# A change to a kernel

A Trainium2 kernel in raw Bass. Each change is traced through the code before it is run; then its result is given, and at the end why.

## The inputs

From the reference program:

~~~python
D_MODEL = 1024
BATCH = 1
SEQ = 512
DEPTH = 2
N_MIXERS = 2
RMS_EPS = 1e-6
LN_EPS = 1e-5
CHUNK = 128
A_WIDTH = 2 * D_MODEL
A_GROUPS = 8
A_GROUP_DIM = A_WIDTH // A_GROUPS
B_WIDTH = 3 * D_MODEL // 2
B_HEADS = 12
B_HEAD_DIM = B_WIDTH // B_HEADS
CONV_WIDTH = 4
RG_C = 8.0
N_A_LAYERS = (DEPTH + 1) // 2
N_B_LAYERS = DEPTH // 2
DEPTH_2 = 1
N_MEM = 256
EPS = 1e-6
FOX_HEADS = 8
FOX_HEAD_DIM = 64
FOX_WIDTH = FOX_HEADS * FOX_HEAD_DIM
Q_BLOCK = 128
GDN_HEADS = 4
GDN_HEAD_DIM = 128
GDN_WIDTH = GDN_HEADS * GDN_HEAD_DIM
CHUNK_2 = 64
MIX_WIDTH = FOX_WIDTH + GDN_WIDTH
IN_PROJ_SIZES = (FOX_WIDTH, FOX_WIDTH, FOX_WIDTH, FOX_HEADS,
                 GDN_WIDTH, GDN_WIDTH, GDN_WIDTH, GDN_WIDTH, GDN_HEADS, GDN_HEADS)
IN_PROJ_WIDTH = sum(IN_PROJ_SIZES)
SPLIT_POINTS = tuple(np.cumsum(IN_PROJ_SIZES)[:-1].tolist())
MEM_HEADS = 4
MEM_HEAD_DIM = D_MODEL // MEM_HEADS
D_FF = 2816
FFN_RESIDUAL_WEIGHT = 0.5
_drawn_inputs = setup_inputs
def setup_inputs(seed=0):
    out = dict(first_inputs(seed))
    for name, value in second_inputs(seed + 1).items():
        if name != "x":
            out[name + "_2"] = value
    return out
def setup_inputs(seed=0):
    import zlib
    import numpy as np
    out = dict(_drawn_inputs(seed))
    spreads = {}
    factors = {'a_ln_w': 3.056,
     'a_ln_b': 7.842,
     'b_gate_a_b': 8.0,
     'b_gate_x_b': 8.0,
     'ffn1_pre_norm_2': 3.209,
     'ffn1_post_norm_2': 4.552,
     'gdn_out_norm_2': 5.106,
     'mix_post_norm_2': 4.205,
     'mem_pre_norm_2': 4.91,
     'mem_kv_norm_2': 3.409,
     'mem_post_norm_2': 17.773,
     'ffn2_pre_norm_2': 87.209,
     'ffn2_post_norm_2': 158.943}
    for name, (base, spread) in spreads.items():
        noise = np.random.default_rng([zlib.crc32(name.encode()), seed]).standard_normal(out[name].shape)
        drawn = base * np.exp(spread * noise) if base else spread * noise
        out[name] = __import__('jax').numpy.asarray(drawn.astype(out[name].dtype))
    for name, factor in factors.items():
        out[name] = (out[name] * factor).astype(out[name].dtype)
    return out
~~~

## The kernel

This version passes the check below. Parts that the changes do not touch are left out, as marked.

~~~python
from contextlib import ExitStack
import numpy as np
import concourse.bass as bass
from concourse import mybir
F32 = mybir.dt.float32
F32R = mybir.dt.float32r
I32 = mybir.dt.int32
ALU = mybir.AluOpType
ACT = mybir.ActivationFunctionType
AX = mybir.AxisListType
P = 128
SEQ = 512
TOK = SEQ // P
D = 1024
KD = D // P
# ... lines 16 to 19 left out
KB = BW // P
FF = 2816
KF = FF // P
FOXH, FOXD = 8, 64
# ... lines 24 to 26 left out
MEM = 256
KM = MEM // P
MH, MHD = 4, 256
RMS_EPS = 1e-6
# ... lines 31 to 33 left out
SLOT = (0, 6, 12, 17)
# ... lines 35 to 42 left out
VEC = {}
# ... lines 44 to 50 left out
        self.name, self.rounds, self.tiles = name, rounds, tiles
# ... lines 52 to 55 left out
PHASES = [
# ... lines 57 to 63 left out
PH = {ph.name: ph for ph in PHASES}
def number(phases):
    base = 0
    for ph in phases:
# ... lines 68 to 87 stand in the diff
        eng.sem_inc(passed, 1)
def _members(kind, *parts):
    return [(f"{name}_{kind}", n) for name, n in parts]
STATS = ("s0", 1), ("s1", 1), ("s2", 1), ("s2b", 1), ("m", 1), ("f1", 1), ("s3", 1), ("mx", 1), ("s4", 1), ("mo", 1), ("s5", 1), ("f2", 1)
SPLITS = ("s0", KD), ("s1", KD), ("s2", KD), ("m", KD), ("s3", KD), ("m2", KD), ("s4", KD), ("s5", KD)
SQUARES = ("s0", KD), ("s1", KD), ("s2", 2 * KD), ("m", KD), ("s3", KD), ("s4", KD), ("s5", KD)
# ... lines 94 to 100 stand in the diff
    *(_members(kind, *FFNS) for kind in ("tg", "tu", "y", "yh", "yl")),
    _members("sg", *FFNS[1:]), _members("neg", ("lam", 1), ("rows", 1)), _members("exp", ("lam", 1), ("rows", 1)),
    *(_members(kind, ("gl", 2 * GH), ("go", GH)) for kind in ("sq", "sums", "diags", "spread", "scaled")),
    *([(f"b_{b}", n * KB), (f"g_{g}", n * 3 * GH)] for b, g, n in (("xb", "xb", 1), ("xc0", "c0", 1), ("taps", "taps", 2), ("xc", "conv", 1))),
    *(_members(kind, ("fx", FOXH * TOK), ("ma", MH * TOK)) for kind in ("s", "nm", "e", "p", "t", "pt")),
# ... lines 106 to 109 left out
class Sems:
    def __init__(self, nc, ctx):
        self.nc, self.ctx, self.made, self.key, self.start = nc, ctx, {}, {}, {}
        for members in SHARED:
            total = 0
# ... lines 115 to 122 left out
    def due(self, name, value):
        return self(name), value + self.start.get(name, 0)
class Chain:
    def __init__(self, eng, sem):
        self.eng, self.sem, self.at, self.n = eng, sem, 0, 0
    def __call__(self, instruction):
        instruction.then_inc(self.sem, 1)
        self.at = self.at + 1
# ... lines 131 to 134 left out
def build(nc, dram, out, phases=PHASES, dump=None):
# ... lines 136 to 138 left out
    with ctx:
# ... lines 140 to 142 left out
        X = place("residual", 0, [KD, SEQ])
        XH = place("x_hi", 16, [KD, SEQ], F32R)
        XL = place("x_lo", 32, [KD, SEQ], F32R)
        F = place("branch_out", 32, [KD, SEQ])
        YAT = 48
        RAW = place("raw_weights", 144, [2, RMAX, P])
        WH = place("weights_hi", 166, [RMAX, P], F32R)
        WL = place("weights_lo", 177, [RMAX, P], F32R)
        T = place("temps", 188, [7, SEQ])
        RB = place("rms_rows", 202, [SEQ])
        IDENT = place("ident", 204, [P])
        ONES = place("ones", 204.5, [P])
        V_ = place("vecs", 205, [NVEC])
        SM = place("small_cols", 206.5, [64])
        SC = place("scratch_cols", 206.75, [128])
        assert NVEC * 4 <= 1536
        def vec(name, k=0):
            return V_[:, bass.ds(VEC[name] + k, 1)] if not isinstance(k, int) else V_[:, VEC[name] + k:VEC[name] + k + 1]
        PS = [ctx.enter_context(nc.psum_tensor(f"bank{i}", [P, SEQ], F32))[:, :] for i in range(8)]
        S = Sems(nc, ctx)
        due = S.due
        units_ready, units_used = S("units_ready"), S("units_used")
        def wait(eng, sem, value):
            wait_alone(eng, sem, value, S("scalar_passed") if eng is nc.scalar else S("gpsimd_passed"))
        A_X = place("a_x", YAT, [KD, SEQ])
# ... lines 168 to 184 left out
        def sp_loads(sp):
            for ph in phases:
                src = dram[ph.name]
                def body(r, parity, pair, ph=ph, src=src):
                    if isinstance(r, int) and ph.base + r == 0:
                        at = 0
                        for j, n in enumerate(ph.units):
                            sp.dma_start(RAW[:, 0, at:at + n, :].rearrange("p t n -> p (t n)"), src[0][:, at * P:(at + n) * P]).then_inc(S(f"raw_first{j}"), 16)
                            at += n
                        return
                    if not (isinstance(r, int) and ph.base + r < 2):
                        sp.wait_ge(units_ready, 4 * (ph.base - 1) + 4 * r)
                    sp.dma_start(RAW[:, parity, 0:ph.tiles, :].rearrange("p t n -> p (t n)"), src[r]).then_inc(S(f"raw{parity}"), 16)
                rounds(sp, ph, body)
        def split_unit(pool, ph, r, j, parity):
            n, at = ph.units[j], sum(ph.units[:j])
# ... lines 201 to 226 left out
                def body(r, parity, pair, ph=ph, after_first=after_first):
                    very_first = isinstance(r, int) and ph.base + r == 0
                    if not very_first:
                        loaded(pool, ph, parity, pair)
                    for j in range(4):
                        if very_first:
                            pool.wait_ge(*due(f"raw_first{j}", 16))
                        split_unit(pool, ph, r, j, parity)
                    if first(r) and after_first:
                        after_first()
                rounds(pool, ph, body)
        def feature_tile(pe, ph, r, js, ps, xh, xl, ready=None):
            k, last_k = 0, sum(ph.units[j] for j in js) - 1
            for j in js:
                pe.wait_ge(units_ready, ph.used(r, j))
                for t in range(ph.units[j]):
                    if ready:
                        ready(k)
                    wh, wl = WH[:, SLOT[j] + t, :], WL[:, SLOT[j] + t, :]
# ... lines 246 to 250 left out
        def tile_pair(pe, ph, banks, xh, xl, ready):
            for k in range(KD):
                ready(k)
                for i in range(2):
# ... lines 255 to 257 left out
                    wh, wl = WH[:, SLOT[j] + t, :], WL[:, SLOT[j] + t, :]
# ... lines 259 to 264 left out
        def token_tiles(pe, ph, r, parity, banks, xh, xl, ready=None, free=None):
            for j in range(4):
# ... lines 267 to 270 left out
                wh = WH[:, SLOT[j]:SLOT[j] + 4, :].rearrange("p t n -> p (t n)")
                wl = WL[:, SLOT[j]:SLOT[j] + 4, :].rearrange("p t n -> p (t n)")
# ... lines 273 to 283 left out
        def pe_sum(pe, name, acc, ps, count=KD, ntok=TOK):
# ... lines 285 to 288 left out
        def pe_spread(pe, name, diag, ps, n=SEQ):
            pe.wait_ge(*due(f"{name}_diag", 1))
            nc.tensor.matmul(ps[:, 0:n], ONES[:, :], diag, start=True, stop=True).then_inc(S(f"{name}_rows"), 1)
        def inverse_root(step, out_, x, scratch):
            y, z, w = scratch
# ... lines 294 to 310 stand in the diff
                col.unsqueeze(2).to_broadcast([P, n, P]), ALU.mult).then_inc(S(f"{name}_diag"), 1)
        def act_split(act, name, k, parity, src, gain, ready, sq_scales=(None,)):
            ready()
            n = len(sq_scales)
            nc.scalar.activation(XH[:, k, :], src, ACT.Copy, scale=gain).then_inc(S(f"{name}_hi"), 1)
            for q, sc in enumerate(sq_scales):
                if not (isinstance(k, int) and k < 2):
                    wait(act, *due(f"{name}_added", (k - 1) * n))
                kw = {} if sc is None else {"scale": sc}
                nc.scalar.activation(T[:, 2 * q + parity, :], src, ACT.Square, **kw).then_inc(S(f"{name}_sq"), 1)
        def dve_split(dve, name, k, parity, src, gain, accs):
            dve.wait_ge(*due(f"{name}_hi", k + 1))
            nc.vector.scalar_tensor_tensor(out=XL[:, k, :], in0=src, scalar=gain, in1=XH[:, k, :].bitcast(F32), op0=ALU.mult, op1=ALU.subtract).then_inc(S(f"{name}_lo"), 1)
            n = len(accs)
# ... lines 325 to 335 stand in the diff
            nc.scalar.activation(dst, ps[:, 0:n], ACT.Copy).then_inc(S(f"{name}_rb"), 1)
        PV, PU, PO = PH["a_v"], PH["a_ug"], PH["a_out"]
        COL = SM[:, 0:4]
        MV = SM[:, 8:16].rearrange("p (t c) -> p t c", c=2)
        RSTD = SM[:, 16:20]
        def act_setup(act):
            for i in range(4):
                act.dma_start(A_X[:, 2 * i:2 * i + 2, :], dram["x"][:, 2 * i:2 * i + 2, :]).then_inc(S(f"x_in{i}"), 16)
# ... lines 344 to 348 left out
            for k in range(KD):
                act_split(act, "s0", k, k % 2, A_X[:, k, :], vec("norm0", k), lambda: wait(act, *due(f"x_in{k // 2}", 16)))
        def dve_setup(dve, step):
            nc.vector.memset(ONES[:, :], 1.0).then_inc(S("ones"), 1)
# ... lines 353 to 362 stand in the diff
            nc.gpsimd.affine_select(out=IDENT[:, :], in_=IDENT[:, :], compare_op=ALU.not_equal, fill=1.0, base=0,
                                    pattern=[[-1, P]], channel_multiplier=1).then_inc(S("ident"), 1)
# ... lines 365 to 384 left out
            def body(r, parity, pair):
                if parity:
                    if isinstance(r, int):
                        wait(act, *due("s0_diag", 1))
                    wait(act, units_used, PV.used(r, 3))
                    for i in range(TOK):
                        nc.scalar.activation(A_V[:, i, bass.ds(pair * SEQ, SEQ)], PS[i], ACT.Gelu_apprx_tanh, scale=COL[:, i:i + 1]).then_inc(S("a_v_free"), 1)
                    if isinstance(r, int):
                        act_rows(act, "s0", PS[6], RB[:, :])
# ... lines 394 to 396 left out
            def body(r, parity, pair):
                if parity:
                    for i in range(TOK):
                        dve.wait_ge(*due("a_v_free", pair * 4 + (i + 1)))
                        step(nc.vector.bn_stats(BN[:, i, pair, :], A_V[:, i, bass.ds(pair * SEQ, SEQ)]))
# ... lines 402 to 430 left out
            def body(r, parity, pair):
                wait(act, *due("a_tu", r + 1))
                nc.scalar.activation(T[:, 3, :], T[:, 0, :], ACT.Gelu_apprx_tanh).then_inc(S("a_gu"), 1)
                wait(act, *due("a_tg", r + 1))
                nc.scalar.activation(T[:, 4, :], T[:, 1, :], ACT.Tanh, scale=0.5).then_inc(S("a_th"), 1)
                wait(act, *due("a_y", r + 1))
                nc.scalar.activation(A_YH[:, r, :], T[:, 5, :], ACT.Copy).then_inc(S("a_yh"), 1)
# ... lines 438 to 469 left out
            def body(r, parity, pair):
                bank_free(pe, "a_x", r)
                feature_tile(pe, PO, r, range(4), PS[parity], A_YH, A_YL,
                             (lambda k: pe.wait_ge(*due("a_yl", k + 1))) if first(r) else None)
            rounds(pe, PO, body)
        def act_a_out(act):
            wait(act, *due("a_yl", KA))
            act.dma_start(X[:, :, :], dram["x"]).then_inc(S("x_again"), 16)
            rounds(act, PO, lambda r, parity, pair: act_split(
                act, "s1", r, parity, X[:, r, :], vec("norm1", r), lambda: wait(act, *due("a_x", r + 1))))
        def dve_a_out(dve, step):
            dve.wait_ge(*due("x_again", 16))
# ... lines 482 to 489 stand in the diff
        NG = SM[:, 24:32]
        def log1p_exp_neg_abs(dve, step, name, out_, x, e, s2):
# ... lines 492 to 518 left out
            nc.vector.tensor_tensor(NG, V_[:, VEC["normf"]:VEC["normf"] + KD], V_[:, VEC["ffn1_pre"]:VEC["ffn1_pre"] + KD], ALU.mult).then_inc(S("lru_cols"), 1)
# ... lines 520 to 552 left out
        def act_b_in(act):
# ... lines 554 to 579 left out
            def body(r, parity, pair):
# ... lines 581 to 584 left out
                nc.scalar.activation(B_XC[:, parity, :], B_XB[:, parity, XB0:XB0 + SEQ], ACT.Identity,
                                     scale=V_[:, bass.ds(VEC["conv"] + 3 * KB + r, 1)], bias=V_[:, bass.ds(VEC["conv_b"] + r, 1)]).then_inc(S("b_xc0"), 1)
# ... lines 587 to 596 left out
            round_y(last - 1)
            gate_activations(last, 1)
# ... lines 599 to 606 stand in the diff
            def conv(r, parity):
                dve.wait_ge(*due("b_xc0", r + 1))
# ... lines 609 to 670 left out
        def pe_b_out(pe):
            def products(bank, j, ts):
                for t in ts:
                    k = 3 * j + t
                    pe.wait_ge(*due("b_yl", k + 1))
                    wh, wl = WH[:, SLOT[j] + t, :], WL[:, SLOT[j] + t, :]
# ... lines 677 to 699 left out
        def act_b_out(act):
            rounds(act, PBO, lambda r, parity, pair: act_split(
                act, "s2", r, parity, X[:, r, :], NG[:, bass.ds(r, 1)], lambda: wait(act, *due("b_x", r + 1)),
                (None, vec("normf", r))))
        def dve_b_out(dve, step):
            def body(r, parity, pair):
# ... lines 706 to 713 stand in the diff
                if first(r):
                    pe.wait_ge(*due(before_bank[0], before_bank[1]))
                    tile_pair(pe, ph, PS[0:2], XH, XL, lambda k: pe.wait_ge(*due(f"{stat}_lo", k + 1)))
                    after_sum(0)
                    return
                for i, read in enumerate((f"{f}_tg", f"{f}_tu")):
                    bank_free(pe, read, r)
                    feature_tile(pe, ph, r, (2 * i, 2 * i + 1), PS[2 * parity + i], XH, XL)
                    if isinstance(r, int) and r == 1 and i == 0:
                        after_sum(1)
# ... lines 724 to 726 left out
            def body(r, parity, pair):
                wait(act, *due(f"{f}_tg", r + 1))
                nc.scalar.activation(T[:, 2, :], T[:, 0, :], ACT.Silu).then_inc(S(f"{f}_sg"), 1)
                wait(act, *due(f"{f}_y", r + 1))
                nc.scalar.activation(Y_H[:, r, :], T[:, 3, :], ACT.Copy).then_inc(S(f"{f}_yh"), 1)
# ... lines 732 to 734 left out
            def body(r, parity, pair):
                dve.wait_ge(units_used, ph.used(r, 1))
                nc.vector.tensor_tensor(T[:, 0, :], PS[2 * parity], RB[:, :], ALU.mult).then_inc(S(f"{f}_tg"), 1)
                dve.wait_ge(units_used, ph.used(r, 3))
                nc.vector.tensor_tensor(T[:, 1, :], PS[2 * parity + 1], RB[:, :], ALU.mult).then_inc(S(f"{f}_tu"), 1)
                dve.wait_ge(*due(f"{f}_tu", r + 1))
                dve.wait_ge(*due(f"{f}_sg", r + 1))
                nc.vector.tensor_tensor(T[:, 3, :], T[:, 1, :], T[:, 2, :], ALU.mult).then_inc(S(f"{f}_y"), 1)
                dve.wait_ge(*due(f"{f}_yh", r + 1))
                nc.vector.tensor_tensor(Y_L[:, r, :], T[:, 3, :], Y_H[:, r, :].bitcast(F32), ALU.subtract).then_inc(S(f"{f}_yl"), 1)
            rounds(dve, ph, body)
        def act_branch_tile(act, n, k, parity, src, to=F):
            nc.scalar.activation(to[:, k, :], src, ACT.Copy).then_inc(S(f"{n}_f"), 1)
# ... lines 748 to 760 stand in the diff
                if first(r):
                    pe.wait_ge(*due(f"{f}_tu", PH[f"{f}_up"].rounds))
                bank_free(pe, f"{n}_sq", r)
                feature_tile(pe, ph, r, range(4), PS[parity], Y_H, Y_L,
                             (lambda k: pe.wait_ge(*due(f"{f}_yl", k + 1))) if first(r) else None)
                if after and isinstance(r, int):
                    after(r)
            rounds(pe, ph, body)
        def act_ffn_down(act, f, n, after=None):
            ph = PH[f"{f}_down"]
            def body(r, parity, pair):
                wait(act, units_used, ph.used(r, 3))
                act_branch_tile(act, n, r, parity, PS[parity])
                if after and isinstance(r, int):
                    after(r)
            rounds(act, ph, body)
# ... lines 777 to 790 stand in the diff
        def pool_residuals(pool, n, gain, weight, f):
            for k in POOL_TILES:
                pool.wait_ge(*due(f"{n}_f", k + 1))
                nc.gpsimd.tensor_scalar(f[:, k, :], f[:, k, :], vec(gain, k), weight, ALU.mult, ALU.mult).then_inc(S("pool_scaled"), 1)
            pool.wait_ge(*due(f"{n}_rb", 1))
            pool.wait_ge(*due("pool_scaled", base_of[n] + len(POOL_TILES)))
            for i, k in enumerate(POOL_TILES):
                nc.gpsimd.tensor_tensor(f[:, k, :], f[:, k, :], RB[:, :], ALU.mult).then_inc(S("pool_scaled"), 1)
                pool.wait_ge(*due("pool_scaled", base_of[n] + len(POOL_TILES) + i + 1))
                nc.gpsimd.tensor_tensor(X[:, k, :], f[:, k, :], X[:, k, :], ALU.add).then_inc(S("pool_x"), 1)
        base_of = {"mo": 0, "f2": 2 * len(POOL_TILES)}
        def x_ready(n, k, pooled):
            if not pooled:
                return due(f"{n}_x", k + 1)
# ... lines 805 to 824 stand in the diff
                for q, acc in enumerate((ACC, ACC2)):
                    for t in range(TOK):
                        last = nc.tensor.matmul(PS[7][:, 4 * q + t:4 * q + t + 1], acc[:, t * P:(t + 1) * P], ONES[:, 0:1], start=True, stop=True)
                last.then_inc(S("s2_sum"), 1)
            else:
# ... lines 830 to 851 stand in the diff
        MKT = [(place("mem_k_t_a", 144 + 8, [3, MEM]), 3), (place("mem_k_t_b", 155 + 8, [3, MEM]), 3), (place("mem_k_t_c", YAT + 62.0625, [2, MEM]), 2)]
        MKT = [t[:, i, :] for t, n in MKT for i in range(n)]
# ... lines 854 to 856 left out
        MSQ, MACC, MDIAG, MROW = T[:, 2, :].rearrange("p (a b) -> p a b", b=MEM), T[:, 3, 0:MEM], T[:, 3, MEM:2 * MEM], T[:, 5, 0:MEM]
        MCOL = SM[:, 8:8 + KM]
# ... lines 859 to 878 left out
        def act_mem_norm(act, r):
            if r == 1:
                act_rows(act, "m", PS[4], MROW, n=MEM)
                for k in range(KD):
                    act.wait_ge(*due("m_scaled", k + 1))
# ... lines 884 to 891 stand in the diff
                    nc.vector.scalar_tensor_tensor(out=MK_RAW[:, k, :], in0=MK_RAW[:, k, :], scalar=vec("mem_kv", k), in1=MROW, op0=ALU.mult, op1=ALU.mult).then_inc(S("m_scaled"), 1)
                for k in range(KD):
# ... lines 894 to 897 left out
        def pe_mem_keys(pe):
            def body(r, parity, pair):
                if first(r):
                    pe.wait_ge(*due("m_lo", KD))
                for i in range(2):
                    if not (isinstance(r, int) and r < 2):
                        pe.wait_ge(*due("mk", r * 2 + (i - 3)))
                    feature_tile(pe, PMK, r, (2 * i, 2 * i + 1), key_bank(2 * parity + i), MK_HI, MK_LO)
                if first(r):
                    pe_sum(pe, "f1", ACC, PS[7])
                elif isinstance(r, int) and r == 1:
                    pe_spread(pe, "f1", DIAG, PS[6])
            rounds(pe, PMK, body)
        def act_mem_key(act, k):
            act.wait_ge(units_used, PMK.used(k // 2, 2 * (k % 2) + 1))
            nc.scalar.activation(MKT[k], key_bank(k), ACT.Copy).then_inc(S("mk"), 1)
# ... lines 914 to 920 stand in the diff
                if k < 4:
                    act_mem_key(act, 4 + k)
            act_join(act, "f1", "s3", "mix_pre", before)
        PFV, PFQ, PSM, PGQ, PGZ, PMO = (PH[n] for n in ("fox_v", "fox_qk", "small", "gdn_qkv", "gdn_z", "mix_out"))
        FQ = place("fox_q", YAT, [4, SEQ])
        FK = place("fox_k", YAT + 8, [4, SEQ])
        FV = place("fox_v_rows", YAT + 16, [TOK, SEQ])
        GQKV = place("gdn_qkv_t", YAT + 24, [12, SEQ])
        GZ = place("gdn_z_t", YAT + 48, [GH, SEQ])
# ... lines 930 to 964 left out
        def pe_mix_in(pe):
            def fox_v(r, parity, pair):
# ... lines 967 to 973 stand in the diff
                    pe_spread(pe, "s3", DIAG, PS[6])
            rounds(pe, PFV, fox_v)
            for r in range(2):
                for j in range(4):
# ... lines 978 to 988 stand in the diff
                    feature_tile(pe, PFQ, r, (2 * i, 2 * i + 1), PS[2 * parity + i], XH, XL)
            rounds(pe, PFQ, fox_qk)
        NCONV, NTILES = 3 * GH, 4 * GH
# ... lines 992 to 994 left out
        def pe_mix_half(pe, t, half):
# ... lines 996 to 1005 left out
            for q in range(4):
                k = 4 * half + q
                wh, wl, ps = WH[:, SLOT[j] + q, :], WL[:, SLOT[j] + q, :], PS[5 + t % 2]
# ... lines 1009 to 1023 left out
        def dve_mix_taps(dve, t):
            dve.wait_ge(*due("g_c0", t + 1))
            acc = T[:, 2 + t % 2, :]
            for tap in range(3):
                conv = nc.vector.scalar_tensor_tensor(out=acc, in0=G_XB[t % 2][:, 5 + tap:5 + tap + SEQ], scalar=vec("gconv", NCONV * tap + t), in1=acc, op0=ALU.mult, op1=ALU.add)
# ... lines 1029 to 1032 left out
        def dve_mix_gate(dve, t):
            to, x, name = (GQKV[:, t, :], T[:, 2 + t % 2, :], "g_qkv") if t < NCONV else (GZ[:, t - NCONV, :], T[:, 4 + t % 2, :], "g_zs")
# ... lines 1035 to 1041 left out
        def act_mix_end(act, t):
            if t < NCONV:
                act.wait_ge(*due("g_conv", t + 1))
                nc.scalar.activation(GQKV[:, t, :], T[:, 2 + t % 2, :], ACT.Tanh, scale=0.5).then_inc(S("g_th"), 1)
            else:
                act.wait_ge(*due("g_z", t - NCONV + 1))
                nc.scalar.activation(GZ[:, t - NCONV, :], T[:, 4 + t % 2, :], ACT.Tanh, scale=0.5).then_inc(S("g_th"), 1)
        def act_mix_in(act):
# ... lines 1050 to 1056 stand in the diff
            nc.scalar.activation(SM[64:68, 21:22], V_[64:68, VEC["a_log"]:VEC["a_log"] + 1], ACT.Exp).then_inc(S("a_exp"), 1)
            act_exp_neg(act, "rows", T[:, 4, :])
            act.wait_ge(*due("cols_t", 1))
            nc.scalar.activation(COLS[:, :, 0:100], PS[5].rearrange("p (t c) -> p t c", t=TOK)[:, :, 0:100], ACT.Copy).then_inc(S("cols"), 1)
        def pe_cols(pe):
            pe.wait_ge(*due("rows", 1))
            for i in range(TOK):
# ... lines 1064 to 1075 stand in the diff
            for pad in G_XB:
                step(nc.vector.memset(pad[:, 0:8], 0.0))
            log1p_exp_neg_abs(dve, step, "rows", LP, X_, E_, S2_)
            f, b, g, e = (slice(n, n + 8 if n == 0 else n + GH) for n in (F_ROWS, B_ROWS, G_ROWS, E_ROWS))
            step(nc.vector.scalar_tensor_tensor(out=E_[f, :], in0=X_[f, :], scalar=0.0, in1=LP[f, :], op0=ALU.min, op1=ALU.subtract))
# ... lines 1081 to 1090 left out
            nc.vector.tensor_tensor(R_[e, :].rearrange("p (n c) -> p n c", c=CH), chunks[:, :, CH - 1:CH].to_broadcast([GH, SEQ // CH, CH]), chunks, ALU.subtract).then_inc(S("rows"), 1)
# ... lines 1092 to 1101 left out
        def pe_fox(pe):
            pe.wait_ge(*due("fk", PFQ.rounds))
            for i in range(STEPS + 5):
                h, qt = divmod(i, TOK)
                if i < STEPS:
# ... lines 1107 to 1110 left out
                    n, rows = (qt + 1) * P, slice(64 * (h % 2), 64 * (h % 2) + 64)
# ... lines 1112 to 1330 left out
        def dve_gdn_products(dve, step):
            def decay_exponent(p):
# ... lines 1333 to 1339 stand in the diff
            step(nc.vector.tensor_scalar(NC[:, 0:16], NC[:, 0:16], GD ** -0.5, None, ALU.mult))
            dve_diags(dve, "gl", NC, 0)
# ... lines 1342 to 1546 left out
        def dve_chunks(dve, step):
# ... lines 1548 to 1550 left out
            for p in range(TOK):
# ... lines 1552 to 1561 left out
                    dve.wait_ge(*due("c_o", p - 1))
                nc.vector.tensor_tensor(GVN[:, p % 2, :], GU_[:, p, :], PS[p % 2], ALU.add).then_inc(S("c_vn"), 1)
# ... lines 1564 to 1570 stand in the diff
            dve_diags(dve, "go", cols, 0)
            dve.wait_ge(*due("go_gated", TOK))
            for h in range(GH):
                if h < GH - 1:
                    dve_diags(dve, "go", cols, h + 1)
                dve.wait_ge(*due("go_spread", h + 1))
                nc.vector.scalar_tensor_tensor(out=T[:, 4 + h % 2, :], in0=GO[:, h, :], scalar=vec("out_norm"), in1=PS[4 + h % 2], op0=ALU.mult, op1=ALU.mult).then_inc(S("go_scaled"), 1)
# ... lines 1578 to 1580 left out
        F2 = place("branch_out_2", YAT, [KD, SEQ])
# ... lines 1582 to 1588 left out
        def pe_branch(pe, ph, n, ready=None):
            def body(r, parity, pair):
                for i in range(2):
                    if not (isinstance(r, int) and r < 2):
                        pe.wait_ge(*due(f"{n}_sq", r * 2 + (i - 3)))
                    feature_tile(pe, ph, r, (2 * i, 2 * i + 1), PS[2 * parity + i], XH, XL, ready if first(r) and i == 0 else None)
            rounds(pe, ph, body)
        def act_branch(act, ph, n, to):
            def body(r, parity, pair):
                for i in range(2):
                    wait(act, units_used, ph.used(r, 2 * i + 1))
                    if not (isinstance(r, int) and r == 0):
                        wait(act, *due(f"{n}_added", r * 2 + (i - 1)))
                    nc.scalar.activation(to[:, r * 2 + i, :], PS[2 * parity + i], ACT.Copy).then_inc(S(f"{n}_f"), 1)
                    nc.scalar.activation(T[:, i, :], PS[2 * parity + i], ACT.Square).then_inc(S(f"{n}_sq"), 1)
            rounds(act, ph, body)
# ... lines 1605 to 1617 stand in the diff
            act.wait_ge(*due("mem_in", 32))
            for k in range(KD):
                nc.scalar.activation(MXH[:, k, :], MRAW[:, k, :], ACT.Copy, scale=vec("mem_kv", k)).then_inc(S("m2_hi"), 1)
# ... lines 1621 to 1625 left out
        def pe_mem_kv(pe):
# ... lines 1627 to 1638 left out
            def queries(r, parity, pair):
# ... lines 1640 to 1644 left out
                for i in range(2):
# ... lines 1646 to 1648 left out
                    if isinstance(r, int) and r == 1 and i == 0:
                        pe_spread(pe, "s4", DIAG, PS[6])
            rounds(pe, PMQ, queries)
        def act_mem_kv(act):
            def values(n):
                act.wait_ge(units_used, PMV.used(2 * n + 1, 3))
# ... lines 1655 to 1669 stand in the diff
                    dve.wait_ge(units_used, PMQ.used(r, 2 * i + 1))
                    nc.vector.scalar_tensor_tensor(out=MQ[:, r * 2 + i, :], in0=PS[2 * parity + i], scalar=MHD ** -0.5, in1=RB[:, :], op0=ALU.mult, op1=ALU.mult).then_inc(S("mq"), 1)
# ... lines 1672 to 1748 left out
        full = reached("ffn2_down")
# ... lines 1750 to 1836 left out
        def _(dve):
# ... lines 1838 to 1846 left out
            if reached("ffn1_down"):
                dve_between(dve, step)
# ... lines 1849 to 1855 stand in the diff
                dve_gdn_products(dve, step)
                dve_levels(dve, step)
                dve_chunks(dve, step)
                dve_mem_prepare(dve)
                dve_branch(dve, PMO, "mx")
            if reached("mem_o"):
# ... lines 1862 to 1873 stand in the diff
                dve.wait_ge(*due("f2_rb", 1))
                for k in range(KD):
                    if k not in POOL_TILES:
                        dve_residual(dve, step, "f2", k, "ffn2_post", 0.5, F, True)
# ... lines 1878 to 1890 left out
def layout(i):
# ... lines 1892 to 1908 left out
    FOX, GDN = FOXH * FOXD, GH * GD
    at = np.cumsum([0, FOX, FOX, FOX, FOXH, GDN, GDN, GDN, GDN, GH, GH])
# ... lines 1911 to 1951 left out
~~~

## The check

Each version is built for the chip and then run in the instruction-level simulator with its race detector on. The run must end, and the outputs must be finite and agree with the reference within bounds. A version can fail by a data race, a semaphore race, a deadlock, NaN or inf, wrong values, a read of memory that it has not written, or a refusal by the build. The simulator fills memory that was never written with NaN and refuses most reads of bytes that still belong to an earlier tile.

## Change 1, to the kernel above

~~~diff
--- before.py
+++ after.py
@@ -68,20 +68,24 @@
         ph.base = base
         base += ph.rounds
         assert ph.rounds % 2 == 0
-def rounds(eng, ph, body, step=None):
+def rounds(eng, ph, body, step=None, last_apart=False):
     before = step.n if step else 0
     for parity in range(2):
         body(parity, parity, 0)
     if ph.rounds > 2:
         per_pair = step.n - before if step else 0
-        with eng.Fori(1, ph.rounds // 2) as pair:
-            if per_pair:
-                step.at = pair * per_pair + before
-            for parity in range(2):
-                body(pair * 2 + parity, parity, pair)
+        if ph.rounds // 2 - last_apart > 1:
+            with eng.Fori(1, ph.rounds // 2 - last_apart) as pair:
+                if per_pair:
+                    step.at = pair * per_pair + before
+                for parity in range(2):
+                    body(pair * 2 + parity, parity, pair)
         if step:
             assert step.n == before + 2 * per_pair, "a pair's steps differ from the peeled pair's"
             step.at = step.n = before + per_pair * (ph.rounds // 2)
+        if last_apart:
+            for parity in range(2):
+                body(ph.rounds - 2 + parity, parity, ph.rounds // 2 - 1)
 def wait_alone(eng, sem, value, passed):
     eng.wait_ge(sem, value)
     if not isinstance(value, int):
@@ -94,7 +98,7 @@
 BRANCHES = ("f1", KD), ("mx", KD), ("mo", KD), ("f2", KD)
 FFNS = ("a", KA), ("ffn1", KF), ("ffn2", KF)
 SHARED = [
-    _members("sum", *(s for s in STATS if s[0] != "s2b")), _members("diag", *STATS), _members("rows", *STATS), _members("rb", *STATS),
+    _members("sum", *(s for s in STATS if s[0] != "s2b")), _members("diag", *STATS), _members("rows", *STATS), _members("rb", *(s for s in STATS if s[0] not in ("s2", "f1", "mx"))),
     _members("hi", *SPLITS), _members("lo", *SPLITS), _members("sq", *SQUARES), _members("added", *SQUARES),
     *(_members(kind, *BRANCHES) for kind in ("f", "sq", "added")),
     _members("x", ("f1", KD), ("mx", KD), ("mo", KD - 3), ("f2", KD - 3)),
@@ -294,17 +298,22 @@
             step(nc.vector.tensor_scalar(y.bitcast(I32), x.bitcast(I32), -0.5, float(0x5F3759DF), ALU.mult, ALU.add))
             step(nc.vector.tensor_scalar(w, x, -0.5, None, ALU.mult))
             for i in range(3):
-                step(nc.vector.tensor_tensor(z, y, y, ALU.mult))
-                step(nc.vector.tensor_tensor(z, z, w, ALU.mult))
+                step(nc.vector.tensor_tensor(z, y, w, ALU.mult))
+                step(nc.vector.tensor_tensor(z, z, y, ALU.mult))
                 step(nc.vector.scalar_tensor_tensor(out=out_ if i == 2 else y, in0=z, scalar=1.5, in1=y, op0=ALU.add, op1=ALU.mult))
-        def scratch(n, k=3):
-            return [SC[:, i * 32:i * 32 + n] for i in range(k)]
-        def dve_column(dve, step, name, ps, col, width, eps, n=TOK):
+        def scratch(n):
+            return [PS[7][:, 128:128 + n], SC[:, 0:n], SC[:, 32:32 + n]]
+        def bank_cols(n, i=0):
+            return PS[7][:, 224 + 32 * i:224 + 32 * i + n]
+        def dve_column(dve, step, name, ps, width, eps, n=TOK, col=None):
             dve.wait_ge(*due(f"{name}_sum", 1))
-            x = SC[:, 96:96 + n]
+            x = PS[7][:, 96:96 + n]
             step(nc.vector.tensor_scalar(x, ps, 1.0 / width, eps, ALU.mult, ALU.add))
-            inverse_root(step, col, x, scratch(n))
-        def dve_diag(dve, step, name, col, diag, n=TOK):
+            inverse_root(step, bank_cols(n), x, scratch(n))
+            if col is not None:
+                step(nc.vector.tensor_copy(col, bank_cols(n)))
+        def dve_diag(dve, step, name, diag, n=TOK, at=0):
+            col = bank_cols(n, at)
             nc.vector.tensor_tensor(
                 diag.rearrange("p (a b) -> p a b", b=P),
                 IDENT[:, :].unsqueeze(1).to_broadcast([P, n, P]),
@@ -325,11 +334,13 @@
             for q, acc in enumerate(accs):
                 dve.wait_ge(*due(f"{name}_sq", k * n + (q + 1)))
                 sq = T[:, 2 * q + parity, :]
+                bank, total = acc
                 if first(k):
-                    nc.vector.tensor_copy(acc, sq).then_inc(S(f"{name}_added"), 1)
+                    nc.vector.tensor_copy(bank, sq).then_inc(S(f"{name}_added"), 1)
                 else:
                     dve.wait_ge(*due(f"{name}_added", (k - 1) * n + q + 1))
-                    nc.vector.tensor_tensor(acc, acc, sq, ALU.add).then_inc(S(f"{name}_added"), 1)
+                    to = total if isinstance(k, int) and k == KD - 1 else bank
+                    nc.vector.tensor_tensor(to, bank, sq, ALU.add).then_inc(S(f"{name}_added"), 1)
         ACC, ACC2, DIAG = T[:, 4, :], T[:, 5, :], T[:, 6, :]
         def act_rows(act, name, ps, dst, n=SEQ):
             wait(act, *due(f"{name}_rows", 1))
@@ -353,10 +364,10 @@
             dve.wait_ge(*due("vecs_in", 16))
             for k in range(KD):
                 dve.wait_ge(*due(f"x_in{k // 2}", 16))
-                dve_split(dve, "s0", k, k % 2, A_X[:, k, :], vec("norm0", k), [ACC])
+                dve_split(dve, "s0", k, k % 2, A_X[:, k, :], vec("norm0", k), [(PS[5], ACC)])
             dve.wait_ge(*due("ident", 2))
-            dve_column(dve, step, "s0", PS[7][:, 0:4], COL, D, RMS_EPS)
-            dve_diag(dve, step, "s0", COL, DIAG)
+            dve_column(dve, step, "s0", PS[7][:, 0:4], D, RMS_EPS, col=COL)
+            dve_diag(dve, step, "s0", DIAG)
         def pool_setup(pool):
             nc.gpsimd.memset(IDENT[:, :], 0.0).then_inc(S("ident"), 1)
             pool.wait_ge(*due("ident", 1))
@@ -482,8 +493,8 @@
             def body(r, parity, pair):
                 dve.wait_ge(units_used, PO.used(r, 3))
                 nc.vector.tensor_tensor(X[:, r, :], PS[parity], X[:, r, :], ALU.add).then_inc(S("a_x"), 1)
-                dve_split(dve, "s1", r, parity, X[:, r, :], vec("norm1", r), [ACC])
-            rounds(dve, PO, body)
+                dve_split(dve, "s1", r, parity, X[:, r, :], vec("norm1", r), [(PS[5], ACC)])
+            rounds(dve, PO, body, last_apart=True)
         PB, PBO = PH["b_in"], PH["b_out"]
         LC = place("lru_cols", 207.25, [4, KB])
         N4, P4, HBA, HBX = (LC[:, i, :] for i in range(4))
@@ -599,8 +610,8 @@
             side_and_root(last, 1)
             round_y(last)
         def dve_b_in(dve, step):
-            dve_column(dve, step, "s1", PS[7][:, 0:4], COL, D, RMS_EPS)
-            dve_diag(dve, step, "s1", COL, DIAG)
+            dve_column(dve, step, "s1", PS[7][:, 0:4], D, RMS_EPS)
+            dve_diag(dve, step, "s1", DIAG)
             def side(r, parity):
                 dve.wait_ge(units_used, PB.used(r, 3))
                 nc.vector.tensor_tensor(B_TG[:, parity, :], PS[2 * parity + 1], RB[:, :], ALU.mult).then_inc(S("b_tg"), 1)
@@ -706,8 +717,8 @@
                 dve.wait_ge(units_used, PBO.used(r, 3))
                 nc.vector.tensor_tensor(X[:, r, :], PS[parity], X[:, r, :], ALU.add).then_inc(S("b_x"), 1)
                 dve.wait_ge(*due("b_x", r + 1))
-                dve_split(dve, "s2", r, parity, X[:, r, :], NG[:, bass.ds(r, 1)], [ACC, ACC2])
-            rounds(dve, PBO, body)
+                dve_split(dve, "s2", r, parity, X[:, r, :], NG[:, bass.ds(r, 1)], [(PS[4], ACC), (PS[5], ACC2)])
+            rounds(dve, PBO, body, last_apart=True)
         def pe_ffn_up(pe, f, stat, before_bank, after_sum):
             ph = PH[f"{f}_up"]
             def body(r, parity, pair):
@@ -748,13 +759,16 @@
             if not (isinstance(k, int) and k < 2):
                 wait(act, *due(f"{n}_added", k - 1))
             nc.scalar.activation(T[:, parity, :], src, ACT.Square).then_inc(S(f"{n}_sq"), 1)
+        SUM_BANK = {"f1": 6, "mx": 6, "mo": 5, "f2": 5}
         def dve_branch_tile(dve, n, k, parity):
+            bank = PS[SUM_BANK[n]]
             dve.wait_ge(*due(f"{n}_sq", k + 1))
             if first(k):
-                nc.vector.tensor_copy(ACC, T[:, parity, :]).then_inc(S(f"{n}_added"), 1)
+                nc.vector.tensor_copy(bank, T[:, parity, :]).then_inc(S(f"{n}_added"), 1)
             else:
                 dve.wait_ge(*due(f"{n}_added", k))
-                nc.vector.tensor_tensor(ACC, ACC, T[:, parity, :], ALU.add).then_inc(S(f"{n}_added"), 1)
+                to = ACC if isinstance(k, int) and k == KD - 1 else bank
+                nc.vector.tensor_tensor(to, bank, T[:, parity, :], ALU.add).then_inc(S(f"{n}_added"), 1)
         def pe_ffn_down(pe, f, n, after=None):
             ph = PH[f"{f}_down"]
             def body(r, parity, pair):
@@ -777,14 +791,14 @@
         def dve_ffn_down(dve, step, f, n, after=None):
             def body(r, parity, pair):
                 dve_branch_tile(dve, n, r, parity)
-                if after and isinstance(r, int):
+                if after and isinstance(r, int) and r < 2:
                     after(r)
-            rounds(dve, PH[f"{f}_down"], body)
-            dve_column(dve, step, n, PS[7][:, 0:4], COL, D, RMS_EPS)
-            dve_diag(dve, step, n, COL, DIAG)
+            rounds(dve, PH[f"{f}_down"], body, last_apart=True)
+            dve_column(dve, step, n, PS[7][:, 0:4], D, RMS_EPS)
+            dve_diag(dve, step, n, DIAG)
         def dve_residual(dve, step, n, k, gain, weight, f, pooled=False):
-            t = T[:, 5, :]
-            step(nc.vector.scalar_tensor_tensor(out=t, in0=f[:, k, :], scalar=vec(gain, k), in1=RB[:, :], op0=ALU.mult, op1=ALU.mult))
+            t = PS[7]
+            step(nc.vector.scalar_tensor_tensor(out=t, in0=f[:, k, :], scalar=vec(gain, k), in1=PS[6], op0=ALU.mult, op1=ALU.mult))
             nc.vector.scalar_tensor_tensor(out=X[:, k, :], in0=t, scalar=weight, in1=X[:, k, :], op0=ALU.mult, op1=ALU.add).then_inc(S(f"{n}_x"), 1)
             dve.wait_ge(*x_ready(n, k, pooled))
         POOL_TILES = (2, 4, 7)
@@ -805,20 +819,20 @@
             if k in POOL_TILES:
                 return due("pool_x", base_of[n] // 2 + POOL_TILES.index(k) + 1)
             return due(f"{n}_x", k + 1 - sum(q < k for q in POOL_TILES))
-        def dve_join(dve, step, n, gain, weight, nxt, next_gain, f=F, pooled=False):
-            dve.wait_ge(*due(f"{n}_rb", 1))
-            for k in range(KD):
-                if not (pooled and k in POOL_TILES):
+        def dve_join(dve, step, n, gain, weight, nxt, next_gain, bank, f=F, pooled=False):
+            dve.wait_ge(*due(f"{n}_rb" if pooled else f"{n}_rows", 1))
+            for k in range(KD + 1):
+                if k < KD and not (pooled and k in POOL_TILES):
                     dve_residual(dve, step, n, k, gain, weight, f, pooled)
-                dve.wait_ge(*x_ready(n, k, pooled))
-                dve_split(dve, nxt, k, k % 2, X[:, k, :], vec(next_gain, k), [ACC])
+                if k >= 1:
+                    dve.wait_ge(*x_ready(n, k - 1, pooled))
+                    dve_split(dve, nxt, k - 1, (k - 1) % 2, X[:, k - 1, :], vec(next_gain, k - 1), [(bank, ACC)])
         def act_join(act, n, nxt, next_gain, before=None, pooled=False):
             for k in range(KD):
                 if before:
                     before(k)
                 act_split(act, nxt, k, k % 2, X[:, k, :], vec(next_gain, k), lambda: wait(act, *x_ready(n, k, pooled)))
-        C2, CF = SM[:, 4:8], SM[:, 20:24]
-        RB1 = T[:, 6, :]
+        C2, CF = bank_cols(TOK), bank_cols(TOK, 1)
         def pe_between(pe, i):
             if i == 0:
                 pe.wait_ge(*due("s2_added", 2 * KD))
@@ -830,22 +844,21 @@
                 pe_spread(pe, "s2", T[:, 0, :], PS[6])
                 pe_spread(pe, "s2b", T[:, 1, :], PS[5])
         def dve_between(dve, step):
-            dve_column(dve, step, "s2", PS[7][:, 0:4], C2, D, RMS_EPS)
-            x = SC[:, 96:100]
-            step(nc.vector.tensor_tensor(x, C2, C2, ALU.mult))
+            dve_column(dve, step, "s2", PS[7][:, 0:4], D, RMS_EPS, col=SM[:, 4:8])
+            x, x_bank = SM[:, 20:24], PS[7][:, 96:100]
+            step(nc.vector.tensor_tensor(x, C2, SM[:, 4:8], ALU.mult))
             step(nc.vector.tensor_tensor(x, x, PS[7][:, 4:8], ALU.mult))
-            step(nc.vector.tensor_scalar(x, x, 1.0 / D, RMS_EPS, ALU.mult, ALU.add))
-            inverse_root(step, CF, x, scratch(TOK))
-            step(nc.vector.tensor_tensor(CF, CF, C2, ALU.mult))
-            dve_diag(dve, step, "s2", C2, T[:, 0, :])
-            dve_diag(dve, step, "s2b", CF, T[:, 1, :])
-            dve.wait_ge(*due("s2_rb", 1))
+            step(nc.vector.tensor_scalar(x_bank, x, 1.0 / D, RMS_EPS, ALU.mult, ALU.add))
+            inverse_root(step, CF, x_bank, scratch(TOK))
+            step(nc.vector.tensor_tensor(CF, CF, SM[:, 4:8], ALU.mult))
+            dve_diag(dve, step, "s2", T[:, 0, :])
+            dve_diag(dve, step, "s2b", T[:, 1, :], at=1)
+            dve.wait_ge(*due("s2_rows", 1))
             for k in range(KD):
-                last = nc.vector.scalar_tensor_tensor(out=X[:, k, :], in0=X[:, k, :], scalar=vec("normf", k), in1=RB1, op0=ALU.mult, op1=ALU.mult)
+                last = nc.vector.scalar_tensor_tensor(out=X[:, k, :], in0=X[:, k, :], scalar=vec("normf", k), in1=PS[6], op0=ALU.mult, op1=ALU.mult)
             last.then_inc(S("x2"), 1)
             dve.wait_ge(*due("s2b_rb", 1))
         def act_between(act):
-            act_rows(act, "s2", PS[6], RB1)
             act_rows(act, "s2b", PS[5], RB[:, :])
             act.dma_start(MK_RAW[:, :, :], dram["mem"]).then_inc(S("mem_in"), 16)
         PMK = PH["mem_k"]
@@ -884,8 +897,8 @@
                     nc.scalar.activation(MK_HI[:, k, :], MK_RAW[:, k, :], ACT.Copy).then_inc(S("m_hi"), 1)
         def dve_mem_norm(dve, step, r):
             if r == 0:
-                dve_column(dve, step, "m", PS[5][:, 0:KM], MCOL, D, RMS_EPS, n=KM)
-                dve_diag(dve, step, "m", MCOL, MDIAG, n=KM)
+                dve_column(dve, step, "m", PS[5][:, 0:KM], D, RMS_EPS, n=KM, col=MCOL)
+                dve_diag(dve, step, "m", MDIAG, n=KM)
             else:
                 dve.wait_ge(*due("m_rb", 1))
                 for k in range(KD):
@@ -914,7 +927,6 @@
         def act_mem_keys(act):
             for k in range(4):
                 act_mem_key(act, k)
-            act_rows(act, "f1", PS[6], RB[:, :])
             def before(k):
                 if k == 4:
                     act.wait_ge(units_used, PMK.used(3, 3))
@@ -967,7 +979,7 @@
                 if first(r):
                     pe.wait_ge(*due("f1_sq", KD))
                     pe.wait_ge(*due("mk", KD))
-                token_tiles(pe, PFV, r, parity, PS[0:4], XH, XL, lambda k: pe.wait_ge(*due("s3_lo", k + 1)))
+                token_tiles(pe, PFV, r, parity, PS[2:6], XH, XL, lambda k: pe.wait_ge(*due("s3_lo", k + 1)))
                 if first(r):
                     pe_sum(pe, "s3", ACC, PS[7])
                 else:
@@ -978,11 +990,13 @@
                     k = 4 * r + j
                     pe.wait_ge(units_ready, PSM.used(r, j))
                     wh, wl = WH[:, SLOT[j], :], WL[:, SLOT[j], :]
-                    nc.tensor.matmul(PS[4], wh, XH[:, k, :], start=k == 0, stop=False)
-                    nc.tensor.matmul(PS[4], wl, XH[:, k, :], start=False, stop=False)
-                    nc.tensor.matmul(PS[4], wh, XL[:, k, :], start=False, stop=k == KD - 1).then_inc(units_used, 1)
+                    nc.tensor.matmul(PS[1], wh, XH[:, k, :], start=k == 0, stop=False)
+                    nc.tensor.matmul(PS[1], wl, XH[:, k, :], start=False, stop=False)
+                    nc.tensor.matmul(PS[1], wh, XL[:, k, :], start=False, stop=k == KD - 1).then_inc(units_used, 1)
             def fox_qk(r, parity, pair):
                 if first(r):
+                    pe.wait_ge(*due("rows_x", 1))
+                elif isinstance(r, int) and r == 1:
                     pe.wait_ge(*due("fv", TOK))
                 for i, read in enumerate(("fq", "fk")):
                     bank_free(pe, read, r)
@@ -1050,7 +1064,7 @@
             act.wait_ge(*due("s3_diag", 1))
             act.wait_ge(units_used, PFV.used(1, 3))
             for i in range(TOK):
-                nc.scalar.activation(FV[:, i, :], PS[i], ACT.Copy, scale=COL[:, i:i + 1]).then_inc(S("fv"), 1)
+                nc.scalar.activation(FV[:, i, :], PS[2 + i], ACT.Copy, scale=COL[:, i:i + 1]).then_inc(S("fv"), 1)
             act_rows(act, "s3", PS[6], RB[:, :])
             act.wait_ge(*due("rows_x", 1))
             nc.scalar.activation(T[B_ROWS:B_ROWS + GH, 3, :], T[B_ROWS:B_ROWS + GH, 2, :], ACT.Tanh, scale=0.5).then_inc(S("beta_tanh"), 1)
@@ -1064,12 +1078,12 @@
                 last = nc.tensor.transpose(PS[5][:, i * P:i * P + 100], R_[0:100, i * P:(i + 1) * P], IDENT[0:100, 0:100])
             last.then_inc(S("cols_t"), 1)
         def dve_mix_in(dve, step):
-            dve_column(dve, step, "s3", PS[7][:, 0:4], COL, D, RMS_EPS)
-            dve_diag(dve, step, "s3", COL, DIAG)
+            dve_column(dve, step, "s3", PS[7][:, 0:4], D, RMS_EPS, col=COL)
+            dve_diag(dve, step, "s3", DIAG)
             dve.wait_ge(*due("s3_rb", 1))
             X_, LP, E_, S2_ = T[:, 2, :], T[:, 6, :], T[:, 4, :], T[:, 5, :]
             dve.wait_ge(units_used, PSM.used(1, 3))
-            step(nc.vector.tensor_tensor(X_, PS[4], RB[:, :], ALU.mult))
+            step(nc.vector.tensor_tensor(X_, PS[1], RB[:, :], ALU.mult))
             nc.vector.tensor_scalar(X_, X_, vec("small_bias"), None, ALU.add).then_inc(S("rows_x"), 1)
             dve.wait_ge(*due("rows_x", 1))
             step(nc.vector.memset(R_[:, :], 0.0))
@@ -1333,7 +1347,7 @@
                 for h in range(GH):
                     last = nc.vector.tensor_scalar(T[:, DEC[p % 2], h * P:(h + 1) * P], GR[:, h, tile_of(p)], COLS[:, p, G_ROWS + h:G_ROWS + h + 1], 0.0, ALU.subtract, ALU.min)
                 last.then_inc(S("g_dec"), 1)
-            x = SC[:, 96:128]
+            x = PS[7][:, 96:128]
             dve.wait_ge(*due("gl_sums", 8))
             step(nc.vector.tensor_scalar(x, PS[7][:, 0:32], 4 * RMS_EPS, None, ALU.add))
             inverse_root(step, NC, x, scratch(32))
@@ -1564,7 +1578,7 @@
                 if p < TOK - 1:
                     dve.wait_ge(*due("c_kv", p + 1))
                     nc.vector.tensor_tensor(GST[:, (p + 1) % 2, :], GST[:, (p + 1) % 2, :], PS[4 + p % 2], ALU.add).then_inc(S("c_st"), 1)
-            x, cols = SC[:, 96:112], SM[:, 32:48]
+            x, cols = PS[7][:, 96:112], SM[:, 32:48]
             dve.wait_ge(*due("go_sums", GH))
             step(nc.vector.tensor_scalar(x, PS[7][:, 0:16], 4.0 / GD, 4 * RMS_EPS, ALU.mult, ALU.add))
             inverse_root(step, cols, x, scratch(16))
@@ -1605,13 +1619,15 @@
         def dve_branch(dve, ph, n):
             def body(r, parity, pair):
                 for i in range(2):
+                    bank = PS[SUM_BANK[n]]
                     dve.wait_ge(*due(f"{n}_sq", r * 2 + (i + 1)))
                     if first(r) and i == 0:
-                        nc.vector.tensor_copy(ACC, T[:, i, :]).then_inc(S(f"{n}_added"), 1)
+                        nc.vector.tensor_copy(bank, T[:, i, :]).then_inc(S(f"{n}_added"), 1)
                     else:
                         dve.wait_ge(*due(f"{n}_added", r * 2 + i))
-                        nc.vector.tensor_tensor(ACC, ACC, T[:, i, :], ALU.add).then_inc(S(f"{n}_added"), 1)
-            rounds(dve, ph, body)
+                        to = ACC if isinstance(r, int) and r == ph.rounds - 1 and i == 1 else bank
+                        nc.vector.tensor_tensor(to, bank, T[:, i, :], ALU.add).then_inc(S(f"{n}_added"), 1)
+            rounds(dve, ph, body, last_apart=True)
         def act_mem_prepare(act):
             act.wait_ge(units_used, PMO.used(0, 0))
             act.dma_start(MRAW[:, :, :], dram["mem"]).then_inc(S("mem_in"), 16)
@@ -1655,15 +1671,14 @@
                 for i in range(KM):
                     nc.scalar.activation(MVR[:, i, n * SEQ:(n + 1) * SEQ], PS[4 + i], ACT.Copy, scale=MCOL[:, i:i + 1]).then_inc(S("mv"), 1)
             values(0)
-            act_rows(act, "mx", PS[6], RB[:, :])
             act_join(act, "mx", "s4", "mem_pre", lambda k: values(1) if k == 4 else None)
             act_rows(act, "s4", PS[6], RB[:, :])
         def dve_mem_kv(dve, step):
-            dve_column(dve, step, "mx", PS[7][:, 0:4], COL, D, RMS_EPS)
-            dve_diag(dve, step, "mx", COL, DIAG)
-            dve_join(dve, step, "mx", "mix_post", 1.0, "s4", "mem_pre", f=F2)
-            dve_column(dve, step, "s4", PS[7][:, 0:4], COL, D, RMS_EPS)
-            dve_diag(dve, step, "s4", COL, DIAG)
+            dve_column(dve, step, "mx", PS[7][:, 0:4], D, RMS_EPS)
+            dve_diag(dve, step, "mx", DIAG)
+            dve_join(dve, step, "mx", "mix_post", 1.0, "s4", "mem_pre", PS[3], f=F2)
+            dve_column(dve, step, "s4", PS[7][:, 0:4], D, RMS_EPS)
+            dve_diag(dve, step, "s4", DIAG)
             dve.wait_ge(*due("s4_rb", 1))
             def queries(r, parity, pair):
                 for i in range(2):
@@ -1849,7 +1864,7 @@
                 dve_ffn_up(dve, step, "ffn1")
                 dve_mem_squares(dve)
                 dve_ffn_down(dve, step, "ffn1", "f1", lambda r: dve_mem_norm(dve, step, r))
-                dve_join(dve, step, "f1", "ffn1_post", 0.5, "s3", "mix_pre")
+                dve_join(dve, step, "f1", "ffn1_post", 0.5, "s3", "mix_pre", PS[0])
             if reached("mix_out"):
                 dve_mix_in(dve, step)
                 dve_fox(dve, step)
@@ -1862,12 +1877,12 @@
                 dve_mem_kv(dve, step)
                 dve_mem_attention(dve, step)
                 dve_branch(dve, PMEMO, "mo")
-                dve_column(dve, step, "mo", PS[7][:, 0:4], COL, D, RMS_EPS)
-                dve_diag(dve, step, "mo", COL, DIAG)
-                dve_join(dve, step, "mo", "mem_post", 1.0, "s5", "ffn2_pre", f=F2, pooled=full)
+                dve_column(dve, step, "mo", PS[7][:, 0:4], D, RMS_EPS)
+                dve_diag(dve, step, "mo", DIAG)
+                dve_join(dve, step, "mo", "mem_post", 1.0, "s5", "ffn2_pre", PS[4], f=F2, pooled=full)
             if reached("ffn2_down"):
-                dve_column(dve, step, "s5", PS[7][:, 0:4], COL, D, RMS_EPS)
-                dve_diag(dve, step, "s5", COL, DIAG)
+                dve_column(dve, step, "s5", PS[7][:, 0:4], D, RMS_EPS)
+                dve_diag(dve, step, "s5", DIAG)
                 dve.wait_ge(*due("s5_rb", 1))
                 dve_ffn_up(dve, step, "ffn2")
                 dve_ffn_down(dve, step, "ffn2", "f2")
~~~

### Trace

1. Hunks in order.
   - `rounds`: `last_apart` peels the final pair.
   - SHARED: `rb` loses s2, f1, mx.
   - `inverse_root`, `scratch`, `bank_cols`, `dve_column`, `dve_diag`: columns move to PS[7] (96.., 128.., 224.., 256..).
   - `dve_split`, `dve_branch_tile`, `dve_branch`: running sums move to a bank; the last add goes to ACC.
   - Call sites: s0 and s1 use PS[5]; s2 uses PS[4] and PS[5]; f1 and mx use PS[6]; mo and f2 use PS[5]; the joins use PS[0], PS[3], PS[4].
   - `dve_residual`: temp in PS[7], rows read from PS[6].
   - `dve_join`: split runs one tile behind.
   - `dve_between`, `act_between`, `act_mem_keys`, `act_mem_kv`: three `act_rows` removed.
   - Mix input: value tiles move to PS[2:6], the small product to PS[1].
   - gl and go: x moves to PS[7].

2. `rounds`. PO has 8 rounds: peeled 0 and 1, `Fori(1, 3)` covers 2 to 5, then `body(6, 0, 3)` and `body(7, 1, 3)` run with integers. PMO has 4 rounds: `4 // 2 - 1 > 1` is false, so there is no loop, and bodies 2 and 3 follow. No `last_apart` call passes `step`. Would integer r=6 or 7 trigger `after` again? `r < 2` now guards it.

3. Last add. For k=7, `isinstance(k, int) and k == KD - 1` holds in the peeled pair, so `tensor_tensor(ACC, bank, sq)` writes ACC before the last `added`. In `dve_branch`, `r == ph.rounds - 1 and i == 1` gives r=3, i=1, tile 7. `pe_sum` therefore reads a written ACC. Every printed `dve_split` call passes `(bank, total)` pairs, and s2 fills both ACC and ACC2.

4. Two PSUM inputs? The Trainium skill's PSUM page says that VectorE may take at most one tensor input from PSUM. The root's operands are y in PS[7], z and w in SC. `y*w`, `z*y` and `in0=z, in1=y` each have one PSUM input, which explains the reordered multiplication. `dve_diag` takes IDENT from SBUF with a PSUM column. `C2 * SM[:, 4:8]`, `x * PS[7][:, 4:8]` and `CF * SM[:, 4:8]` have one each. The residual's first instruction has f in SBUF and PS[6]; its second has PS[7] and X. The bank adds have the bank and T. All writes are 4-byte, so this closes.

5. Column overlap. Sums occupy 0:32, x 96:128, y 128:160, columns 224:228 and 256:260. With n=32 they still do not meet. `dve_between` copies C2 to SM[:, 4:8] before the second root, and that root writes 256:260. `dve_diag("s2b", at=1)` reads 256:260 and s2 reads 224:228. COL is copied where ACT needs it as a scale (s0, s3), MCOL for m; the copy precedes the diag increment that ACT waits for.

6. PS[7] against TensorE. `pe_sum` for a stat waits for its `added`, and VectorE touches the columns only after `name_sum`. In the f1 and mx joins, residual 7 writes PS[7] at k=7 and split 7 follows at k=8, so `s3_added` 8 comes after every PS[7] residual of the f1 join. The m root runs in PS[7] during ffn1_down round 0; the f1 sum comes only in PMK, after all of `f1_added`. The gl and go roots follow their sums, and the spreads need diags that come later. The LN use of `scratch` and some TensorE bank choices are in left-out lines.

7. f1 join. VectorE waits `f1_rows` and reads PS[6]; no ACT reader remains there. The split writes PS[0]. Was PS[0] read out? `f1_sq` 8 follows ACT's copy and square of it. Could `key_bank` be PS[0]? Its definition is left out, but PMK round 0 writes key banks with no wait on the last f1 reads, which fits banks 2 to 5; PE's f1 spread and sum take 6 and 7. The new PS[2:6] tiles wait for `mk` KD, so key reads are finished.

8. F lies on XL, both at 32. Iteration k runs residual k, reading F[k], then split k-1, writing XL[k-1] over F[k-1]. F[k-1] was read one iteration earlier, and `x_ready` was waited for. The lag is safe. ACT: split k-1 on VectorE needs `hi` k and `sq` k; ACT's tile k-1 needs x of k-1 and `added` k-2, both issued earlier. No cycle: at k=0 only residual 0 runs, and at k=8 only split 7.

9. Mix input. The small product goes to PS[1], whose last reader was covered by `f1_sq`. fox_qk round 0 writes PS[0] and PS[1] after `rows_x`, so VectorE's read of PS[1] is done. Round 1 writes PS[2] and PS[3] after `fv` TOK, so ACT's reads of PS[2..5] are done. Cycle? `rows_x` needs `s3_rb`, which needs fv and the PFV spread, all earlier on PE, and PSM units, also earlier on PE. No cycle.

10. mx join. The accumulator is PS[3]. Queries write PS[0] and PS[1] in round 0; in round 1, PS[3] at i=1 comes after `pe_spread("s4")`, which waits for `s4_diag`, after VectorE's last PS[3] access. ACT's `values(1)` reads PS[4] and PS[5], other banks.

11. Pooled join and the end. mo and f2 still wait for `_rb`, so ACT finishes its row read before VectorE reads the spread bank, and GpSimd keeps using RB in SBUF. Their spread calls are left out; every printed 512-wide spread except s2b targets PS[6].

12. Removed waits. `s2_rb` becomes `s2_rows`; PS[6] is next written by VectorE's own f1 sum. `s2b_rb` still gates RB, and the s2b spread completing covers both diags in T[:,0:2]. RB is no longer overwritten for f1 or mx; its next printed writers, s3 and s4, come after their diags. The three dropped members have no printed increment or wait left, so shared starts stay consistent.

13. b_out. PS[4] and PS[5] are first written after `s2_sq` 1, which ACT raises after its gate work in program order; VectorE writes come after the gate work. PBO's printed evacuation is PS[parity].

14. The riskiest new access is VectorE's full-bank PS[7] temp with PS[6] rows; `f1_rows` before it and `s3_added` after it close it. Unseen bank choices leave some doubt, mainly a bank race. The forecast is a pass.

Verdict before the run: it passes the check (chance of passing: 77 in 100).

### Result

The version passed the check. It also gave the right result on a Trainium2 chip.

## Why change 1 passed

A near version read memory that it had not written, or went out of bounds:

~~~text
RuntimeError: Attempt to read data for sbuf tensor mem_key_raw_85 (id: 42) accessed memory that's potentially conflicting with
  - mem_key_lo_86 (line 146, 
~~~

From that version to this one:

~~~diff
--- before.py
+++ after.py
@@ -792,5 +792,5 @@
             def body(r, parity, pair):
                 dve_branch_tile(dve, n, r, parity)
-                if after and isinstance(r, int):
+                if after and isinstance(r, int) and r < 2:
                     after(r)
             rounds(dve, PH[f"{f}_down"], body, last_apart=True)
~~~

The change most easily breaks where peeling the last pair alters what `isinstance(r, int)` means. Before it, only rounds 0 and 1 of `rounds(dve, PH[f"{f}_down"], body)` had an integer `r`, so `after` ran twice. With `last_apart=True` the last pair is called with `ph.rounds - 2 + parity`, an integer too: rounds 6 and 7 here, as the 8 `f1` tiles come one per round.

`dve_mem_norm` runs the `m` column for `r == 0` and takes the `else` branch for any other value. That branch rescales `MK_RAW[:, k, :]` in place. Its `dve.wait_ge(*due("m_rb", 1))` is already met by then and holds nothing back. The guard `and r < 2` keeps the calls to rounds 0 and 1.

The near version differs by that condition alone. Its message is a read of `mem_key_raw_85` that conflicts with `mem_key_lo_86`. Likely the repeated scaling in round 6 or 7 read `MK_RAW` after the low halves had been written over it. The placements are left out; the overlap comes from the message.

The PE and ACT bodies keep the bare `isinstance` test safely, since their `rounds(pe, ph, body)` and `rounds(act, ph, body)` do not peel the last pair. The deciding rule comes from the code.

The trace in hindsight. Step 2 decided it: it asked whether integer `r` of 6 or 7 would call `after` again and closed that on `r < 2`. It did not follow the call into `dve_mem_norm`, where the second scaling of `MK_RAW` is, and step 14 named the PS[7] temporary as the riskiest access instead.



Step 7's "fits banks 2 to 5" for `key_bank` is a guess. Steps 6, 11 and 13 rest partly on left-out bank choices, waits or call order. The simulator pass settles that none of these fails the check, and the separate chip run gave the right result.

To carry over. When a loop's last trips are peeled so that their index becomes a Python integer, check every `isinstance(r, int)` in the body and its callbacks for work meant only for the first trips, above all in-place work on a buffer later reused.
